# A change to a kernel

A Trainium2 kernel in raw Bass. Each change is traced through the code before it is run; then its result is given, and at the end why.

## The inputs

From the reference program:

~~~python
D_MODEL = 1024
BATCH = 1
SEQ = 256
DEPTH = 2
CHUNK = 64
Q_BLOCK = 128
NORM_EPS = 1e-6
RWKV_HEADS = 8
RWKV_HEAD_DIM = 64
RWKV_WIDTH = RWKV_HEADS * RWKV_HEAD_DIM
DECAY_LORA = 64
ICLR_LORA = 64
GATE_LORA = 128
DECAY_SCALE = math.exp(-0.5)
LNX_EPS = 64e-5
MLA_HEADS = 8
Q_LORA = 384
KV_LORA = 256
QK_NOPE = 64
QK_ROPE = 32
V_HEAD = 64
ROPE_THETA = 10000.0
D_FF = 2816
N_EXPERTS = 8
TOP_K = 2
D_FF_EXPERT = 3584
N_DENSE = (DEPTH + 1) // 2
N_MOE = DEPTH // 2
SHIFT_SIZES = (RWKV_WIDTH, RWKV_WIDTH, RWKV_WIDTH, DECAY_LORA, ICLR_LORA, GATE_LORA)
REST_SIZES = (Q_LORA, KV_LORA, QK_ROPE, D_MODEL, D_MODEL)
SHIFT_WIDTH = sum(SHIFT_SIZES)
IN_WIDTH = SHIFT_WIDTH + sum(REST_SIZES)
HEAD_DIM = 64
A_HEADS = 8
IDX_HEADS = 4
IDX_DIM = 64
TOPK_MAX = 256
B_HEADS = 4
B_VDIM = 2 * HEAD_DIM
D_A = A_HEADS * HEAD_DIM
D_B = B_HEADS * B_VDIM
FFN_HIDDEN = -(-8 * D_MODEL // (3 * 256)) * 256
EPS = 1e-6
DENSE_Q_BLOCK = 128
SPARSE_Q_BLOCK = 32
POS_OFFSET_MAX = 4096
def setup_inputs(seed=0):
    out = dict(first_inputs(seed))
    for name, value in second_inputs(seed + 1).items():
        if name != "x":
            out[name + "_2"] = value
    return out
def setup_inputs(seed=0):
    import zlib
    import numpy as np
    out = dict(_drawn_inputs(seed))
    spreads = {}
    factors = {'a0': 3.275,
     'k_k': 4.222,
     'lnx_g': 3.534,
     'lnx_b': 4.752,
     'q_norm': 7.506,
     'kv_norm': 3.501,
     'router_b': 3.096,
     'a_q_norm_2': 8.0,
     'a_k_norm_2': 8.0,
     'idx_k_norm_2': 3.684,
     'b_q_norm_2': 4.416,
     'b_k_norm_2': 4.991,
     'b_subln_2': 3.488}
    for name, (base, spread) in spreads.items():
        noise = np.random.default_rng([zlib.crc32(name.encode()), seed]).standard_normal(out[name].shape)
        drawn = base * np.exp(spread * noise) if base else spread * noise
        out[name] = __import__('jax').numpy.asarray(drawn.astype(out[name].dtype))
    for name, factor in factors.items():
        out[name] = (out[name] * factor).astype(out[name].dtype)
    return out
~~~

## The kernel

This version passes the check below. Parts that the changes do not touch are left out, as marked.

~~~python
import math
from contextlib import ExitStack
import numpy as np
import concourse.bass as bass
import concourse.mybir as mybir
F32 = mybir.dt.float32
I32 = mybir.dt.int32
ALU = mybir.AluOpType
ACT = mybir.ActivationFunctionType
AX = mybir.AxisListType
P = 128
T = 256
TT = T // P
D = 1024
KD = D // P
CHUNK = 64
NCH = T // CHUNK
HEADS = 8
RJ = 4
EPS = 1e-6
LNX_EPS = 64e-5
DECAY = math.exp(-0.5)
SHIFT_M = 14
SHIFT_W = SHIFT_M * P
FF = 2816
FF_E = 3584
EXPERTS = 8
FW = 256
SLOTS = 6
NB = 4
MLA_SCALE = 96 ** -0.5
HEAD_SCALE = 64 ** -0.5
K_SEL = 64
NEG = -1.0e30
GONE = -3.0e38
HELD = [4, 3, 2, 2, 1, 1, 1, 1]
NJ = 6
STRIP = 32
NS = NJ * P // STRIP
SPARE, PAIR = 6, 7
STATIC = [(r, m) for r, n in enumerate(HELD) for m in range(n)]
STRIPS = [(None, j) if c == 0 else STATIC[3 * j + c - 1] if 3 * j + c - 1 < len(STATIC) else
          ((None, PAIR), (None, PAIR), (None, SPARE))[3 * j + c - 1 - len(STATIC)]
          for j in range(NJ) for c in range(4)]
COPIED = [s for s, (r, q) in enumerate(STRIPS) if r is None and q >= SPARE]
SLOTS_E = NS * STRIP
NSTAT, NDYN = len(STATIC), NS - len(STATIC)
LATE = NS * STRIP - 3 * STRIP
FE = 512
# ... lines 50 to 55 stand in the diff
UNSEL = 1024.0
TWO_PI = 2 * math.pi
TWO_PI_HI = 6.28125
ROUND = 1.5 * 2 ** 23
CONST = {}
_at = 0
for _n, _w in [("ident", P), ("freq", 2), ("eps", 3), ("pick_q", 12), ("blk", P), ("eye", 64), ("strict", 64), ("incl", 64), ("lvl0t", 64), ("lvl", 6 * 64),
               ("rot96", 96), ("mla", 384), ("causal", 384), ("reset", T),
               ("tri", P), ("index", EXPERTS), ("row", STRIP), ("held", EXPERTS), ("held_rows", EXPERTS), ("steps", EXPERTS),
               ("nth_row", EXPERTS), ("strip_at", NSTAT), ("again", TT * EXPERTS)]:
    CONST[_n] = (_at, _w)
    _at += _w
NCONST = _at
NEAR = CONST["blk"][0]
MOD_NOW = 8
MODS_EARLY, MODS_SPREAD = 4, 30
def mods_after(piece):
    return mods_until(piece) - mods_until(piece - 1) if piece >= 1 else 0
def mods_ahead(q):
    return (0, 1, 2, 1)[q]
def mods_until(piece):
    return MODS_EARLY + (24 - MODS_EARLY) * min(piece, MODS_SPREAD) // MODS_SPREAD
V1 = {}
_at = 0
for _n, _w in [("ada_b0", 24), ("ada_b1", 24), ("norm_mix", 8), ("norm_ffn", 8), ("tshift_mu", 14), ("w0", 4),
               ("a0", 4), ("k_k", 4), ("k_a", 4), ("r_k", 4), ("lnx_g", 4), ("lnx_b", 4), ("q_norm", 3),
               ("kv_norm", 2), ("c", 8), ("norm_final", 8)]:
    V1[_n] = _at
    _at += _w
V2 = {}
_at = 0
for _n, _w in [("attn_norm", 8), ("ffn_norm", 8), ("gate_bias", 16), ("a_q_norm", 1), ("a_k_norm", 1),
               ("idx_k_norm", 1), ("b_q_norm", 1), ("b_k_norm", 1), ("b_subln", 1), ("diff_lambda", 4)]:
    V2[_n] = _at
    _at += _w
V2_ROWS = _at
B1_PIECES = [(256 * i, 256, [(0, P, 2 * i), (P, P, 2 * i + 1)]) for i in (6, 2, 3, 0, 1, 4, 5)]
B1_REST = [(1792, 256, [(0, P, 14), (P, P, 15)]), (2048, 256, [(0, P, 16), (P, P, 17)]),
           (2304, 160, [(0, P, 18), (64, 96, 19)])] + \
    [(2464 + 256 * i, 256, [(0, P, 20 + 2 * i), (P, P, 21 + 2 * i)]) for i in range(8)]
FILL_OPS, FILL_HALF, FILL_LEVEL = "RR", ("R", "RR"), ("MR", "MR", "MR", "MR", "M")
FILL_CHUNK, FILL_END = ("R", "RM", "RM"), "R"
LATE_MODS, LATE_LEVELS = 12, 5
FILL_ALL = FILL_OPS + "".join(FILL_HALF) + "".join(FILL_LEVEL) + 4 * "".join(FILL_CHUNK) + FILL_END
YA_AT = [[m] for m in range(8)]
GATES_AT = {"B": [[0, 1], [2, 3], [4], [5, 6], [7]], "A": [[8], [9], [10], [11], [12], [13], [14], [15], []]}
B2_PIECES = [(1536, 256, 8), (1792, 68, "idx")] + [(1860 + 256 * i, 256, 11 + 2 * i) for i in range(4)] + \
    [(256 * i, 256, 2 * i) for i in range(4)] + [(at, 256, "nat") for at in (1024, 1280, 2884, 3140)] + \
    [(3396 + 256 * i, 256, "gate") for i in range(8)]
QK_TILES = 19
HN_GROUPS = [(8, 3), (11, 4), (15, 4), (0, 4), (4, 4)]
N_VEC_FIRST, N_VEC = 16, 62
LAM_INIT = [0.8 - 0.6 * math.exp(-0.3 * l) for l in range(2)]
def constants():
    k = np.zeros((P, NCONST), np.float32)
    def put(name, a, rows=slice(0, P)):
        at, w = CONST[name]
        k[rows, at:at + w] = a
    i, j = np.arange(P)[:, None], np.arange(P)[None, :]
    put("ident", i == j)
    put("blk", i // 64 == j // 64)
    ci, cj = i % 64, np.arange(64)[None, :]
# ... lines 118 to 150 left out
    put("strip_at", np.array([STRIP * m for _, m in STATIC], np.float32)[None, :] + 0 * i)
# ... lines 152 to 163 left out
        self.before, self.per = list(self.done), per
# ... lines 165 to 168 left out
def build(nc, A, out):
    ctx = ExitStack()
    with ctx:
# ... lines 172 to 215 left out
        wide_loaded = [sem(f"wide_loaded{i}") for i in range(WIDE)]
        wide_used = [sem(f"wide_used{i}") for i in range(WIDE)]
# ... lines 218 to 331 left out
        Bn, Kn, Vn = (slot4(i).rearrange("p (a n) -> p a n", a=TT) for i in (16, 17, 18))
        bon = tiles(19, 4)
        yT, ysq = tiles(14, 4), tiles(15, 4)
        sq = h
        MV = sh[:, 0:4, :].rearrange("p (a b) t -> p a (b t)", a=TT)
        U = sh[:, 4:8, :].rearrange("p (a b) t -> p a (b t)", a=TT)
        sqk, rsk, sqa, rsy = tiles(16, 4), tiles(17, 4), tiles(0, 5), tiles(18, 4)
        rs = tiles(2, 8)
        mrg1 = tiles(12, 8)
        qraw, qsin, qrot, krot = tiles(0, 8), tiles(2, 8), tiles(4, 8), tiles(6, 8)
        mvn = slot4(8).rearrange("p (a n) -> p a n", a=TT)
        sm1, pb1, pT1 = (slot4(i)[:, 0:768].rearrange("p (b n) -> p b n", b=2) for i in (9, 10, 1))
        oT1 = tiles(15, 4)
        tmp1 = tiles(16, 4)
        kpe = tiles(17, 4)
        FT = FF // P
        hidden = tiles(0, FT)
        hidden_sums = W4[:, FT * T:2 * FT * T]
        h_sums = W4[:, 2 * FT * T:2 * FT * T + 2048].rearrange("p (i k t) -> p i k t", i=4, t=P)
        sums_at = 2 * FT * T + 2048
        weight_sums = [W4[:, sums_at + 2048 * b:sums_at + 2048 * (b + 1)] for b in range(2)]
        parts_at = sums_at + 4096
        parts = [W4[:, parts_at + 1024 * b:parts_at + 1024 * (b + 1)].rearrange("p (i t) -> p i t", t=P) for b in range(3)]
        DOWN_PARTS = [(0, 4), (8, 4), (16, 3)]
        UP_UNITS, DOWN_UNITS = 2 * (FF // FW - 1), D // FW
        UNIT_PIECES = UP_UNITS + DOWN_UNITS * len(DOWN_PARTS)
        def hidden_sums_of(j):
            k0, half = DOWN_PARTS[j]
            return hidden_sums[:, k0 * T:k0 * T + 4 * half * P].rearrange("p (i k t) -> p i k t", i=4, t=P)
        def halves_of_tokens(src, half):
            lo, hi = src[:, 0:half, :], src[:, half:2 * half, :]
            return lo[:, :, 0:P], lo[:, :, P:T], hi[:, :, 0:P], hi[:, :, P:T]
        def weight_sums_of(n, half):
            return weight_sums[n % 2][:, 0:4 * half * P].rearrange("p (i k t) -> p i k t", i=4, t=P)
        def unit_of_piece(n):
            if n < UP_UNITS:
                return n, 0, True
            unit, part = divmod(n - UP_UNITS, len(DOWN_PARTS))
            return UP_UNITS + unit, part, part == len(DOWN_PARTS) - 1
        weights_at, mod_at_slot, late_at_slot = {}, {}, {}
        late_part = [up[:, i // 2, i % 2 * T:i % 2 * T + T] for i in range(4)]
        hgT = W4[:, 0:KD * SLOTS_E].rearrange("p (k s) -> p k s", k=KD)
        y_at = KD * SLOTS_E
        wide_at = y_at + NJ * D
        wide = [ring[:, 2 * i:2 * i + 2, :].rearrange("p a n -> p (a n)") for i in range(3)] + \
            [W4[:, wide_at + 4096 * i:wide_at + 4096 * (i + 1)] for i in range(2)]
        h_nat = sg[:, 0:8, :].rearrange("p (a k) t -> p a (k t)", a=TT)
        pick_in = sh[:, 0:6, :].rearrange("p j t -> p (j t)").rearrange("p (a s) -> p a s", a=TT)
        pick_out = sh[:, 6:12, :]
        def static_slots(ap):
            return ap.rearrange("p (j i) -> p j i", i=P)[:, 0:NSTAT // 3, STRIP:P]
        def first_slots(ap):
            return ap.rearrange("p (j i) -> p j i", i=P)[:, :, 0:STRIP]
        hid_e = sg[:, 0:12, :].rearrange("p (j b) t -> p j (b t)", j=NJ)
        copies = [sg[:, 12:16, :].rearrange("p (b m) t -> p b (m t)", b=2), up]
        def hidT(j, lo, hi):
            return h[:, 2 * j:2 * j + 2, :].rearrange("p m t -> p (m t)")[:, lo:hi] if j < 4 else \
                qa[:, 2 * j - 8:2 * j - 6, :].rearrange("p m t -> p (m t)")[:, lo:hi]
        scratch, scratch_at = sg[:, 8:12, :].rearrange("p j t -> p (j t)"), [0]
        def words(n):
            at = scratch_at[0]
            scratch_at[0] += n
# ... lines 394 to 402 stand in the diff
                row = i * FE + k // 2 * P
                return [(to % WIDE, A["moe_w2"][0, bass.ds(expert, 1), row:row + P, col:col + WAYS])
                        for to, col in ((n - 1, 0), (n, WAYS))]
            w = A["moe_w1" if kind == "g" else "moe_w3"]
            return [(n % WIDE, w[0, bass.ds(expert, 1), k * P:(k + 1) * P, i * FE:(i + 1) * FE])]
        def y_of(j):
            return W4[:, y_at + j * D:y_at + (j + 1) * D]
        AREA_OF = [6, 7, 0, 1, 2, 3]
        qk, qkr = tiles(0, 20), tiles(5, 20)
        avn, bvn = (slot4(i).rearrange("p (a n) -> p a n", a=TT) for i in (10, 11))
        sq2, rs2, rtmp = sh[:, 0:4, :], sh[:, 4:8, :], sh[:, 8:12, :]
        rl = W4[:, 12 * 1024:12 * 1024 + 1536].rearrange("p (h n) -> p h n", h=4)
        sc, wk, gt, eq = (W4[:, 14 * 1024 + i * 384:14 * 1024 + (i + 1) * 384] for i in range(4))
        selm = W4[:, 14 * 1024 + 1536:14 * 1024 + 1920]
        cs_ = W4[:, 13 * 1024 + 512:13 * 1024 + 896]
        sm2, pT2 = (slot4(i)[:, 0:768].rearrange("p (b n) -> p b n", b=2) for i in (16, 17))
        pb2 = W4[:, 0:1536].rearrange("p (b n) -> p b n", b=4)
        oA2, oB2 = tiles(18, 4), tiles(19, 4)
        mrg2, tmp2 = tiles(12, 8), tiles(14, 4)
        xg, sqg = tiles(18, 8), sg[:, 0:8, :]
        picked, placed, unpicked = words(16), words(16), words(16)
        keys, ranks, ids, key_of, left, most, more, need = (words(8) for _ in range(8))
        upto, before, base, nth_at, nth_rank = (words(8) for _ in range(5))
        ahead, expert_of, taken, nth, keyed = (table(EXPERTS, EXPERTS) for _ in range(5))
        spread = words(TT * EXPERTS * EXPERTS).rearrange("p (a r e) -> p a r e", a=TT, e=EXPERTS)
        spread_dyn = words(TT * NDYN * EXPERTS).rearrange("p (a r e) -> p a r e", a=TT, e=EXPERTS)
        dyn_of, dyn_at = table(NDYN, EXPERTS), words(NDYN)
        by_rank, weight_of = table(TT, EXPERTS), table(TT, EXPERTS)
        in_static, in_dyn = table(TT, NSTAT), table(TT, NDYN)
        weight_static, weight_dyn, total = table(TT, NSTAT), table(TT, NDYN), words(TT)
        tied, nth_tied, certain = words(16), words(16), words(2)
        assert scratch_at[0] <= 1024
        logit_parts = sg[:, 12, :]
        router = dict(lg=lambda a: small[:, 32 + 8 * a:40 + 8 * a], m8=lambda a: small[:, 48 + 8 * a:56 + 8 * a],
                      e=lambda a: small[:, 64 + 8 * a:72 + 8 * a], comb=lambda a: small[:, 104 + 8 * a:112 + 8 * a],
                      sel=lambda a: picked[:, 8 * a:8 * a + 8], pos=lambda a: placed[:, 8 * a:8 * a + 8])
        def attention_plan(tag):
            if tag[0] == "mla":
                return sm1, pb1, pT1, oT1, c("mla"), MLA_SCALE, 8, 1
            if tag[0] == "A":
                return sm2, pb2, pT2, oA2, selm, HEAD_SCALE, 8, 1
            return sm2, pb2, pT2, oB2, c("causal"), HEAD_SCALE, 4, 2
        block = ctx.enter_context(nc.Block())
        @block.tensor
        def _(pe):
            reg, count, next_of, read_out, full, stepped = counts_of("pe")
            banks, beside, slots = Turns(NB), ([3], [0] * 4), Turns(SLOTS)
            release, wide_release = [], []
            def mm(o, lhsT, rhs, start=True, stop=True, last=False, skip=False):
                ins = nc.tensor.matmul(o, lhsT, rhs, start=start, stop=stop, skip_group_check=skip)
                if wide_release and not last:
                    ins.then_inc(wide_used[wide_release.pop(0)], 1)
                elif release and not last:
                    ins.then_inc(ring_used[release.pop(0)], 1)
                return ins
            def take(key):
                b, k, per = used_banks[key] = banks.next()
                if k or per:
                    pe.wait_ge(drained[b], count(k, per))
                return bank[b], filled[b]
            def take_beside(key, among=range(4)):
                at, used = beside
# ... lines 465 to 493 left out
            def sumsq(tag, groups, src=sq, take=take):
                pe.wait_ge(squared, next_of("squared"))
                for g, js in enumerate(groups):
                    t, f = take(tag + (g,))
                    contract(t[:, 0:T], len(js), lambda k: ones[:, :], lambda k: src[:, js[k], :]).then_inc(f, 1)
            def sums(tag, mat, n, src, take=take):
                for g in range(0, n, 2):
                    w = min(2, n - g)
                    t, f = take(tag + (g // 2,))
                    mm(t[:, 0:w * T], mat, src[:, g:g + w, :], last=True).then_inc(f, 1)
# ... lines 504 to 519 left out
            def attention(tag, q_of, k_of, v_of, rows, take_scores, beside=None, first=None):
                sm, pb, pT, oT, mask, scale, n, comps = attention_plan(tag)
                def scores(us):
                    ts = [take_scores(tag + ("s", u)) for u in us]
                    for (t, _), u in zip(ts, us):
# ... lines 525 to 583 left out
            def column_sums(t, k, src, by, final=False):
                for a in range(TT):
                    ins = mm(t[:, a:a + 1], src[:, k, a * P:(a + 1) * P], by, False, final, last=final, skip=True)
# ... lines 587 to 641 left out
            def project_tile(tag, kt, src, at, held):
# ... lines 643 to 647 left out
                contract(t[:, 0:T], kt, lambda k: w(k, m * P, m * P + P), lambda k: src[:, k, :]).then_inc(f, 1)
                if m == 16 // kt - 1:
                    release.append(s)
            def project(tag, kt, src, pair=None, parts=None, mods=0):
                def part(at, k):
                    if parts and at == 0:
                        pe.wait_ge(parts, next_of("merged"))
                    return src[:, k, :]
# ... lines 656 to 698 left out
            def seven_products(key, parts_of, unit, behind=None):
                (a, full_a), (b, full_b) = take_at(key + ("a",), 2 * (unit % 4)), (None, None)
                for part, (n, half, src, sums, ready) in enumerate(parts_of):
# ... lines 702 to 706 left out
                    B11, B12, B21, B22 = halves_of_tokens(src, half)
# ... lines 708 to 731 left out
            def hand_mods(n):
                for _ in range(n):
                    s, k, _ = slots.next()
# ... lines 735 to 778 left out
            def experts(norm):
# ... lines 780 to 821 left out
                def weights(n, s):
                    w = wide[n % WIDE]
# ... lines 824 to 829 left out
                for n, (kind, i, k) in enumerate(PIECES):
# ... lines 831 to 836 left out
                    pe.wait_ge(wide_loaded[n % WIDE], (n // WIDE + 1) * 16 * EXPERTS)
                    for j in range(NJ):
                        key = ("e" + kind, i, j) if kind != "d" else ("ed", i, k, j)
                        if first:
                            if kind == "d" and k == 0:
                                if i == CHUNKS_E - 1:
# ... lines 843 to 856 left out
                    wide_release.append(n % WIDE)
# ... lines 858 to 866 left out
                for j in range(NJ):
                    pe.wait_ge(*read_out(("ed", CHUNKS_E - 1, 6, j)))
                for m in range(KD):
                    if m == 4:
                        for j in range(NJ):
                            pe.wait_ge(*read_out(("ed", CHUNKS_E - 1, 7, j)))
# ... lines 873 to 912 left out
            for l in range(2):
# ... lines 914 to 926 left out
                def fill(text):
                    for what in text:
                        if what == "R":
                            rest_tile()
                        elif not l and mods_at[0] < LATE_MODS:
                            s, k, _ = slots.next()
# ... lines 933 to 958 left out
                for _, n, ms in B1_PIECES:
# ... lines 960 to 984 left out
                def turned(name, src, a):
                    t, f = take((name, l, a))
                    for j in range(RJ):
                        ins = nc.tensor.transpose(t[:, j * P:(j + 1) * P], src[:, j, a * P:(a + 1) * P], ident)
# ... lines 989 to 1180 left out
            for l in range(2):
# ... lines 1182 to 1223 left out
                for _, n, kind in B2_PIECES:
# ... lines 1225 to 1290 left out
        def _(act):
# ... lines 1292 to 1310 left out
            def root_of_logs(keys, buf):
                for key, _ in keys:
                    act.wait_ge(*read_out(key))
                at = sum(w for _, w in keys)
# ... lines 1315 to 1395 left out
            def fast_ffn(key, squares, mods=False):
# ... lines 1397 to 1402 left out
                for n in range(UP_UNITS + DOWN_UNITS):
                    unit, to = key + ("unit", n), parts[n % 3]
# ... lines 1405 to 1412 left out
                    fn(to[:, 7, :], psum_of(unit + ("a",))[:, 0:P], ACT.Copy).then_inc(first_copied, one("first_copied"))
# ... lines 1414 to 1417 left out
                    if n < UP_UNITS and n % 2 == 0:
                        act.wait_ge(*read_out(unit + ("b",)))
                        fn(to[:, 0:4, :], to[:, 0:4, :], ACT.Silu).then_inc(silu_ready, 1)
# ... lines 1421 to 1439 left out
            for l in range(2):
# ... lines 1441 to 1483 left out
                for i, m in enumerate([at for _, _, ms in B1_PIECES for _, _, at in ms]):
# ... lines 1485 to 1555 left out
                        fn(sqa[:, :, :], qa[:, 0:5, :], ACT.Square).then_inc(squared, one("squared"))
                    drain_rest(1)
                    if ch == 1:
                        root([(("qa", l, 0), 1)], rs, 384)
                        root([(("qa", l, 1), 1)], rs[:, 1:2, :], 256)
                drain_rest(1)
                for hd in range(4):
                    act.wait_ge(*full(("q", l, hd)))
                    nc.scalar.activation(qraw[0:96, hd, :], psum_of(("q", l, hd))[0:96, 0:T], ACT.Copy
                                         ).then_inc(reader_of(("q", l, hd)), 1)
                act.wait_ge(*read_out(("ymean", l, 1)))
                fn(ysq[:, :, :], yT[:, :, :], ACT.Square).then_inc(squared, one("squared"))
                for hd in range(4, 8):
                    act.wait_ge(*full(("q", l, hd)))
                    nc.scalar.activation(qraw[0:96, hd, :], psum_of(("q", l, hd))[0:96, 0:T], ACT.Copy
                                         ).then_inc(reader_of(("q", l, hd)), 1)
                    if hd == 7:
                        if l == 0:
                            mod_copy(0, 1)
                        root_by_log([(("yvar", l, 0), 2), (("yvar", l, 1), 2)], rsy, 64, 1)
                for hd in range(8):
                    half = slice(64 * (hd % 2), 64 * (hd % 2) + 64)
                    act.wait_ge(*full(("kn_", l, hd // 2)))
                    ins = nc.scalar.activation(krot[0:64, hd, :], psum_of(("kn_", l, hd // 2))[half, 0:T], ACT.Copy)
                    if hd % 2:
                        ins.then_inc(reader_of(("kn_", l, hd // 2)), 1)
                def latent_values(hd):
                    if hd < TT:
                        act.wait_ge(*full(("vn_", l, hd)))
                        nc.scalar.activation(mvn[:, hd, :], psum_of(("vn_", l, hd))[:, 0:512], ACT.Copy
                                             ).then_inc(reader_of(("vn_", l, hd)), 1)
                attention(("mla", l), latent_values)
                if l == 0:
                    scale_mods(0, 3)
                projected_squares("wo", l, (lambda: scale_mods(3, MODS_EARLY)) if l == 0 else None)
                column_roots(("n2", l, 0), 0)
                shift_h(mod[:, 0:8])
                if l == 0:
                    fast_ffn(("ffn", 0), True, True)
                else:
                    act.wait_ge(*full(("logit_parts",)))
                    fn(logit_parts, psum_of(("logit_parts",))[:, 0:T], ACT.Identity, bias=rt[:, KD * STRIP:KD * STRIP + 1]
                       ).then_inc(reader_of(("logit_parts",)), 1)
                    for a in range(TT):
                        for g in range(2):
                            act.wait_ge(*full(("hnat", a, g)))
                            fn(h_nat[:, a, g * 512:(g + 1) * 512], psum_of(("hnat", a, g))[:, 0:512], ACT.Copy
                               ).then_inc(reader_of(("hnat", a, g)), 1)
                    act.wait_ge(logits_ready, next_of("logits_ready"))
                    for a in range(TT):
                        ins = fn(router["e"](a), router["lg"](a), ACT.Exp, bias=small[:, 24 + a:25 + a])
                    ins.then_inc(router_exp, one("router_exp"))
                    act.wait_ge(*full(("lam",)))
                    nc.scalar.activation(small[:, 4:8], psum_of(("lam",))[:, 0:4], ACT.Exp
                                         ).then_inc(reader_of(("lam",)), 1)
                    act.wait_ge(ids_ready, 1)
                    expert = []
                    def load_behind(p):
                        n = p + WIDE
                        if n >= len(PIECES):
                            return
# ... lines 1617 to 1630 stand in the diff
                        act.wait_ge(*full(("static", k)))
                        fn(static_slots(hgT[:, k, :]), psum_of(("static", k))[:, 0:NSTAT * STRIP].rearrange(
                            "p (j i) -> p j i", i=3 * STRIP), ACT.Copy).then_inc(reader_of(("static", k)), 1)
                    for k in range(KD):
                        t = psum_of(("dynamic", k))
                        act.wait_ge(*full(("dynamic", k)))
                        fn(first_slots(hgT[:, k, :]), t[:, 0:NJ * STRIP].rearrange("p (j i) -> p j i", i=STRIP), ACT.Copy)
                        fn(hgT[:, k, LATE:], t[:, NJ * STRIP:NDYN * STRIP], ACT.Copy).then_inc(reader_of(("dynamic", k)), 1)
                        if k:
                            load_behind(k - 1)
                    act.wait_ge(weighted, next_of("weighted"))
                    def copy_hidden(i, j):
                        act.wait_ge(*full(("eht", i, j)))
                        fn(hidT(j, 0, FE), psum_of(("eht", i, j)), ACT.Copy).then_inc(reader_of(("eht", i, j)), 1)
                    for p, (kind, i, k) in enumerate(PIECES):
                        if kind == "g" and k == KD - 1:
# ... lines 1647 to 1657 stand in the diff
                        if kind == "g" and i == 2 and k == KD - 1:
                            for q in range(3):
# ... lines 1660 to 1665 stand in the diff
                square_pair(p)
                fn(sqg[:, 2 * p:2 * p + 2, :], xg[:, 2 * p:2 * p + 2, :], ACT.Square).then_inc(x_squared, one("x_squared"))
            for k in (6, 7):
                act.wait_ge(x_ready, next_of("x_ready"))
                fn(sq[:, k, :], x[:, k, :], ACT.Square).then_inc(x_squared, one("x_squared"))
                fn(sqg[:, k, :], xg[:, k, :], ACT.Square).then_inc(x_squared, one("x_squared"))
            column_roots(("m1", 0, 0), 0, 2)
            column_roots(("nf", 0), 4)
            for l in range(2):
                if l:
                    column_roots(("m1", l, 0), 0)
                def head_squares(i):
                    g, n = HN_GROUPS[i]
                    fn(sq2[:, 0:n, :], qk[:, g:g + n, :], ACT.Square).then_inc(squared, one("squared"))
                def head_roots(i):
                    g, n = HN_GROUPS[i]
                    if i:
                        act.wait_ge(headscaled, len(HN_GROUPS) * l + i)
                    root_by_log([(("hn", l, g, j), min(2, n - 2 * j)) for j in range((n + 1) // 2)], rs2, 64, 0)
                def between(u):
                    if u == 2:
                        act.wait_ge(*read_out(("tr", l, 10)))
                        head_squares(0)
                    elif u == 5:
                        head_roots(0)
                    elif u == 8:
                        act.wait_ge(*read_out(("tr", l, 14)))
                        head_squares(1)
                    elif u == 9:
                        head_roots(1)
                    elif u == 11:
                        for hd in range(4):
                            act.wait_ge(*full(("idx", l, hd)))
                            nc.scalar.activation(rl[:, hd, :], psum_of(("idx", l, hd))[:, 0:384], ACT.Relu, scale=HEAD_SCALE
                                                 ).then_inc(reader_of(("idx", l, hd)), 1)
                    elif u == 12:
                        act.wait_ge(*read_out(("tr", l, 18)))
                        head_squares(2)
                    elif u == 13:
                        head_roots(2)
                    elif u == 16:
                        act.wait_ge(*read_out(("tr", l, 3)))
                        head_squares(3)
                    elif u == 18:
                        head_roots(3)
                    elif u == 20:
                        act.wait_ge(*read_out(("tr", l, 7)))
                        head_squares(4)
                    elif u == 22:
                        head_roots(4)
                def gate_copies(tag, hd):
                    for m in GATES_AT[tag][hd + 1]:
                        act.wait_ge(*full(("gt", l, m)))
                        fn(sg[:, m, :], psum_of(("gt", l, m))[:, 0:T], ACT.Identity, bias=col2(l, "gate_bias", m)
                           ).then_inc(reader_of(("gt", l, m)), 1)
                def beside_b(hd):
                    if hd != 1:
                        gate_copies("B", hd - 2 if hd else -1)
                def beside_a(hd):
                    if hd != 1:
                        gate_copies("A", hd - 2 if hd else -1)
                    if hd == 3:
# ... lines 1728 to 1735 left out
                for _, n, kind in B2_PIECES:
# ... lines 1737 to 1787 left out
        def _(dve):
# ... lines 1789 to 1931 left out
            def token_sums(dst, src, half):
                B11, B12, B21, B22 = halves_of_tokens(src, half)
# ... lines 1934 to 1958 left out
            def add_half(n, width):
                s, _ = mod_at_slot[n]
# ... lines 1961 to 1964 left out
                to = ring[:, s, 0:width] if width > 256 else mod_part[n]
                ins = tt(to, ring[:, s, 0:width], ring[:, s, width:2 * width], ADD)
# ... lines 1967 to 1971 left out
            def fast_ffn(key, add_to_x, mods=False):
                loaded = {}
                def weights(n):
                    _, part, _ = unit_of_piece(n)
# ... lines 1976 to 1988 left out
                def middle_sums(n):
                    A11, A12, A21, A22, S, _, _ = weights(n)
# ... lines 1991 to 1994 left out
                def last_sum(n):
                    A11, A12, A21, A22, S, _, _ = weights(n)
                    dve.wait_ge(dve_step, loaded[n])
                    tt(S[:, 3], A12, S[:, 1], SUB).then_inc(weight_sums_ready, one("weight_sums_ready"))
                def from_first_bank(u):
                    unit, to = key + ("unit", u), parts[u % 3]
                    bank_a = psum_of(unit + ("a",)).rearrange("p (i t) -> p i t", t=P)
                    dve.wait_ge(first_copied, next_of("first_copied"))
                    tt(to[:, 0:6:5, :], to[:, 7:8, :].to_broadcast([P, 2, P]), bank_a[:, 1:3, :], ADD).then_inc(dve_step, 1)
                    dve.wait_ge(dve_step, stepped())
                    tt(to[:, 4, :], to[:, 5, :], bank_a[:, 3, :], ADD).then_inc(reader_of(unit + ("a",)), 1)
                def seventh_product(u):
                    unit, to = key + ("unit", u), parts[u % 3]
# ... lines 2008 to 2010 left out
                    tt(to[:, 3:7:3, :], to[:, 4:6, :], bank_b[:, 0:P].unsqueeze(1).to_broadcast([P, 2, P]), ADD).then_inc(dve_step, 1)
                    loaded["seventh"] = stepped()
                def other_quarters(u):
                    unit, to = key + ("unit", u), parts[u % 3]
                    dve.wait_ge(dve_step, loaded["seventh"])
                    tt(to[:, 1:3, :], to[:, 4:7:2, :], psum_of(unit + ("b",))[:, P:3 * P].rearrange("p (i t) -> p i t", t=P),
                       ADD).then_inc(reader_of(unit + ("b",)), 1)
                def gated(u):
                    _, k, _ = gates.next()
# ... lines 2020 to 2041 left out
                for m in range(2):
                    dve.wait_ge(*full(key + (0, m)))
                    _, k, _ = gates.next()
# ... lines 2045 to 2047 left out
                for n in range(UNIT_PIECES):
                    u, _, final = unit_of_piece(n)
# ... lines 2050 to 2095 left out
            def to_static(dst, src):
                at = 0
                for r, n in enumerate(HELD):
                    if n > 1:
                        V.tensor_copy(dst[:, :, at:at + n], src[:, :, r:r + 1].to_broadcast([P, TT, n]))
                        at += n
                V.tensor_copy(dst[:, :, at:NSTAT], src[:, :, EXPERTS - (NSTAT - at):EXPERTS])
# ... lines 2103 to 2650 left out
        def _(sp_):
            reg, count, next_of, read_out, full, stepped = counts_of("sp")
            slots, wide_until = Turns(SLOTS), {}
            def load(src, kc, n):
                s, k, per = slots.next()
                if k or per:
                    sp_.wait_ge(ring_used[s], k + reg[0] * per if per else k)
                if s in wide_until:
                    sp_.wait_ge(wide_used[s // 2], wide_until.pop(s))
                sp_.dma_start(ring[:, s, 0:kc * n].rearrange("p (c n) -> p c n", c=kc), src).then_inc(ring_loaded[s], 16)
            def rows(w):
                return w.rearrange("(c p) n -> p c n", p=P)
            def matrix(w, kt, mods=0):
                n = 2048 // kt
                for q in range(D // n):
                    if mods:
                        next_modulation(mods_ahead(q))
                    load(rows(w)[:, :, q * n:(q + 1) * n], kt, n)
            handed = [0]
            def next_modulation(n):
                for _ in range(n):
                    i, q = divmod(handed[0], 12)
                    modulation(1, i, q, q + 1)
                    handed[0] += 1
            def modulation(l, i, first=0, last=12):
                for q in range(first, last):
                    load(rows(A["ada_w"][l, i])[:, :, q * 256:(q + 1) * 256], 8, 256)
            def fast_ffn(w1, w3, w2, mods=False):
                def begin_mods(piece_):
                    if mods and mods_after(piece_):
                        next_modulation(mods_after(piece_))
                for q in range(FF // FW):
                    for half, w in enumerate((w1, w3)):
                        load(rows(w)[:, :, q * FW:(q + 1) * FW], KD, FW)
                        begin_mods(2 * q + half)
                for g in range(DOWN_UNITS):
                    for j, (k0, half) in enumerate(DOWN_PARTS):
                        load(rows(w2)[:, k0:k0 + 2 * half, g * FW:(g + 1) * FW], 2 * half, FW)
                        begin_mods(2 + UP_UNITS + g * len(DOWN_PARTS) + j)
            for l in range(2):
                if l == 0:
                    modulation(0, 0, 0, MOD_NOW)
                for i, (at, n, _) in enumerate(B1_PIECES):
                    if l == 0 and i == 3:
                        modulation(0, 0, MOD_NOW)
                    load(rows(A["w_in"][l])[:, :, at:at + n], 8, n)
                tile, mods = 0, 0
                for what in FILL_ALL:
                    if what == "R":
                        if tile % 2 == 0:
                            at, n, _ = B1_REST[tile // 2]
                            load(rows(A["w_in"][l])[:, :, at:at + n], 8, n)
                        tile += 1
                    elif not l and mods < LATE_MODS:
                        modulation(0, 1, mods, mods + 1)
                        mods += 1
                for half in range(2):
                    load(rows(A["w_qb"][l])[:, :, half * 384:half * 384 + 384], 3, 384)
                load(rows(A["w_kvb"][l]), 2, 1024)
                matrix(A["rwkv_out"][l], 4)
                matrix(A["mla_out"][l], 4)
                matrix(A["w_o"][l], 8, 0 if l else MODS_EARLY)
                if l == 0:
                    fast_ffn(A["ffn_w1"][0], A["ffn_w3"][0], A["ffn_w2"][0], True)
                else:
                    sp_.wait_ge(ids_ready, next_of("ids_ready"))
                    def number(r):
# ... lines 2718 to 2727 stand in the diff
                        elif n >= WIDE:
# ... lines 2729 to 2735 stand in the diff
                    for half in range(SLOTS):
                        wide_until[half] = -(-(len(PIECES) - half // 2) // WIDE)
            for l in range(2):
                for at, n, kind in B2_PIECES:
                    load(rows(A["w_in_2"][l])[:, :, at:at + n], 8, n)
                matrix(A["w_up_b_2"][l], 4)
                matrix(A["w_up_a_2"][l], 4)
                matrix(A["w_out_2"][l], 8)
                w = A["w_ffn_in_2"][l]
                fast_ffn(w[:, 0:FF], w[:, FF:2 * FF], A["w_ffn_out_2"][l])
        @block.gpsimd
        def _(pool):
            def vector_in(v, row, src, n=P, col=0):
                r = src.shape[0] if len(src.shape) == 2 else 1
                pool.dma_start(vrow[row:row + r, v, col:col + n],
                               src if len(src.shape) == 2 else src.unsqueeze(0)
                               ).then_inc(vectors_in if v else vectors_first, 16)
            pool.wait_ge(vectors_zeroed, 1)
            tiled = lambda a: a.rearrange("(c p) -> c p", p=P)
            for l in range(2):
                vector_in(l, V1["ada_b0"], tiled(A["ada_b"][l, 0]))
                vector_in(l, V1["ada_b1"], tiled(A["ada_b"][l, 1]))
                for name in ("norm_mix", "norm_ffn", "tshift_mu", "w0", "a0", "k_k", "k_a", "lnx_g", "lnx_b", "q_norm",
                             "kv_norm"):
                    vector_in(l, V1[name], tiled(A[name][l]))
                vector_in(l, V1["r_k"], A["r_k"][l].rearrange("(c q) n -> c (q n)", q=2))
                vector_in(l, V1["c"], tiled(A["c"][0]))
                vector_in(l, V1["norm_final"], tiled(A["norm_final"]))
            for l in range(2):
                for name in ("attn_norm", "ffn_norm", "gate_bias", "b_subln"):
                    vector_in(2, l * V2_ROWS + V2[name], tiled(A[name + "_2"][l]))
                for name in ("a_q_norm", "a_k_norm", "idx_k_norm", "b_q_norm", "b_k_norm"):
                    for col in (0, 64):
                        vector_in(2, l * V2_ROWS + V2[name], A[name + "_2"][l], 64, col)
                vector_in(2, l * V2_ROWS + V2["diff_lambda"], A["diff_lambda_2"][l], 64)
            for l in range(2):
                if l:
                    b, k, _ = used_banks["g", 0, 3]
                    pool.wait_ge(filled[b], k + 1)
                    pool.wait_ge(mod_summed, sent["mod_summed"])
                pool.dma_start(up[0:64, 0, :], A["w_up"][l]).then_inc(up_in, 16)
                pool.dma_start(up[64:128, 0, :], A["a_up"][l]).then_inc(up_in, 16)
                pool.dma_start(up[:, 1, :], A["g_up"][l]).then_inc(up_in, 16)
                if not l:
                    pool.wait_ge(router_zeroed, 1)
                    pool.dma_start(rt[:, 0:KD * STRIP].rearrange("p (c n) -> p c n", c=KD)[:, :, 0:EXPERTS],
                                   A["router_w"][0].rearrange("(c p) n -> p c n", p=P)).then_inc(router_in, 16)
                    pool.dma_start(rt[0:EXPERTS, KD * STRIP:KD * STRIP + 1], A["router_b"].rearrange("o n -> n o")
                                   ).then_inc(router_in, 16)
            pool.wait_ge(strips_known, 1)
            way = [pool.value_load(place_ids[0:1, EXPERTS + q:EXPERTS + q + 1], min_val=0, max_val=EXPERTS - 1)
                   for q in (SPARE, PAIR)]
            for n in range(len(PIECES)):
                pool.wait_ge(wide_loaded[n % WIDE], (n // WIDE + 1) * 16 * EXPERTS)
                if n > 1:
                    pool.wait_ge(wide_used[(n - 2) % WIDE], (n - 2) // WIDE + 1)
                for b in (1, 0):
                    ins = pool.tensor_copy(copies[n % 2][:, b, :], wide[n % WIDE][:, bass.ds(way[b] * WAYS, WAYS)])
                ins.then_inc(copied, 1)
            for l in range(2):
                for part, (g, n) in enumerate(HN_GROUPS):
                    pool.wait_ge(headscaled, len(HN_GROUPS) * l + part + 1)
                    for i in range(0, n, 2):
                        w = min(2, n - i)
                        for to, at in ((0, 32), (32, 0), (64, 96), (96, 64)):
                            ins = pool.tensor_copy(rtmp[to:to + 32, i:i + w, :], qk[at:at + 32, g + i:g + i + w, :])
# ... lines 2802 to 2825 left out
~~~

## The check

Each version is built for the chip and then run in the instruction-level simulator with its race detector on. The run must end, and the outputs must be finite and agree with the reference within bounds. A version can fail by a data race, a semaphore race, a deadlock, NaN or inf, wrong values, a read of memory that it has not written, or a refusal by the build. The simulator fills memory that was never written with NaN and refuses most reads of bytes that still belong to an earlier tile.

## Change 1, to the kernel above

~~~diff
--- before.py
+++ after.py
@@ -50,6 +50,7 @@
 CHUNKS_E = FF_E // FE
 WIDE = 5
 WAYS = 512
+SP_RANKS = 4
 PHASES = [("g", 0), ("u", 0)] + [(kind, i - (kind == "d")) for i in range(1, CHUNKS_E) for kind in "gdu"] + \
     [("d", CHUNKS_E - 1)]
 PIECES = [(kind, i, k) for kind, i in PHASES for k in range(KD)]
@@ -394,9 +395,6 @@
             return scratch[:, at:at + n]
         def table(r, e):
             return words(r * e).rearrange("p (r e) -> p r e", e=e)
-        def by_act(n):
-            kind, _, k = PIECES[n]
-            return n >= WIDE and (k // 2 if kind == "d" else k) % 2 == 1
         def expert_columns(n, expert):
             kind, i, k = PIECES[n]
             if kind == "d":
@@ -1617,14 +1615,12 @@
                         kind, _, k = PIECES[n]
                         if p == 0 or k == 0:
                             expert[:] = [act.value_load(place_ids[0:1, r:r + 1], min_val=0, max_val=EXPERTS - 1)
-                                         for r in range(EXPERTS)]
-                        if not by_act(n):
-                            return
+                                         for r in range(SP_RANKS, EXPERTS)]
                         act.wait_ge(wide_used[n % WIDE], n // WIDE)
                         if kind == "d" and k % 2 == 0:
                             return
-                        for r in range(EXPERTS):
-                            for to, src in expert_columns(n, expert[r]):
+                        for r in range(SP_RANKS, EXPERTS):
+                            for to, src in expert_columns(n, expert[r - SP_RANKS]):
                                 act.dma_start(wide[to][:, r * WAYS:(r + 1) * WAYS], src.rearrange("o p n -> p (o n)")
                                               ).then_inc(wide_loaded[to], 16)
                     for k in range(KD):
@@ -1647,11 +1643,9 @@
                             for j in range(NJ):
                                 act.wait_ge(*full(("eg", i, j)))
                                 fn(hid_e[:, j, :], psum_of(("eg", i, j)), ACT.Silu).then_inc(reader_of(("eg", i, j)), 1)
-                        if kind == "d" and i == CHUNKS_E - 1 and k == 0:
+                        if kind == "u" and i == CHUNKS_E - 1 and k == KD - 1:
                             for j in range(NJ):
                                 copy_hidden(i, j)
-                        if p >= KD - 1:
-                            load_behind(p)
                         if kind == "g" and i and k in (1, 2, 3):
                             copy_hidden(i - 1, 2 * k - 2)
                             copy_hidden(i - 1, 2 * k - 1)
@@ -1660,6 +1654,8 @@
                                 act.wait_ge(*full(("picks", q)))
                                 fn(pick_out[:, 2 * q:2 * q + 2, :], psum_of(("picks", q)).rearrange("p (j t) -> p j t", t=T),
                                    ACT.Copy).then_inc(reader_of(("picks", q)), 1)
+                        if p >= KD - 1:
+                            load_behind(p)
             table_of_roots()
             for p in range(3):
                 act.wait_ge(x_ready, next_of("x_ready"))
@@ -2718,10 +2714,8 @@
                         return sp_.value_load(place_ids[0:1, r:r + 1], min_val=0, max_val=EXPERTS - 1)
                     expert = [number(r) for r in range(EXPERTS)]
                     for n, (kind, i, k) in enumerate(PIECES):
-                        if n and k == 0:
-                            expert = [number(r) for r in range(EXPERTS)]
-                        if by_act(n):
-                            continue
+                        if n == WIDE or n and k == 0:
+                            expert = [number(r) for r in range(SP_RANKS)]
                         if n < SLOTS // 2:
                             for half in (2 * n, 2 * n + 1):
                                 sp_.wait_ge(ring_used[half], slots.done[half])
@@ -2729,7 +2723,7 @@
                             sp_.wait_ge(wide_used[n % WIDE], n // WIDE)
                         if kind == "d" and k % 2 == 0:
                             continue
-                        for r in range(EXPERTS):
+                        for r in range(EXPERTS if n < WIDE else SP_RANKS):
                             for to, src in expert_columns(n, expert[r]):
                                 sp_.dma_start(wide[to][:, r * WAYS:(r + 1) * WAYS], src.rearrange("o p n -> p (o n)")
                                               ).then_inc(wide_loaded[to], 16)
~~~

### Trace

1. The diff, in its order.
 - `SP_RANKS = 4` is a new constant. `by_act` is removed.
 - `load_behind` on the Activation queue now loads ranks 4..7 of every piece n >= 5. It used to load all 8 ranks of selected pieces. It touches `wide_used`, `wide_loaded`, `place_ids` and the `wide` buffers.
 - `copy_hidden(6, j)` moves from piece ("d",6,0) to piece ("u",6,7). It touches the `eht` banks and `hidT`.
 - `load_behind(p)` moves behind the `eht` and `picks` copies.
 - SP loads 8 ranks for n < 5, then ranks 0..3. Its numbers are reloaded at n == 5.

2. Sizes. `CHUNKS_E` = 3584/512 = 7. `PHASES` has 2 + 18 + 1 = 21 entries, so there are 168 pieces. The order is g0 u0, g1 d0 u1, ..., g6 d5 u6, d6. Piece 159 is ("u",6,7), and 160..167 are ("d",6,k).

3. Do all eight ranks arrive? For n = 0..4, SP loops over `range(EXPERTS)` with eight numbers. At n = 5 the condition `n == WIDE` gives four numbers, and the loop takes r = 0..3. On Activation, p = 0 gives n = 5. There `expert` gets ranks 4..7, indexed `expert[r - SP_RANKS]` = 0..3. Columns r*512 to (r+1)*512 are disjoint between the queues and cover 0..4095. At each k == 0, both queues refresh before any return or continue. Each list is long enough.

4. Counts. PE and Pool wait for `(n // WIDE + 1) * 16 * EXPERTS`, 128 per round. Round 0 has eight SP DMAs. Round 1, piece 5 on slot 0, has 4 + 4 DMAs, 256 in all. For "d", an even k loads nothing and an odd k loads slots (n-1)%5 and n%5 with one DMA per rank on each queue, so again 8 per slot. For n = 161 these are slots 0 and 1. The last pair, 166 and 167, fills slots 1 and 2.

5. Can a later round help meet an earlier wait, now that two queues raise one semaphore? Both queues wait `wide_used[n % WIDE] >= n // WIDE` for every n, the even d pieces included, before the pair is issued. That increment comes from PE after its own wait for the slot's full count. So no round m+1 increment can start before all eight DMAs of round m have posted. The Trainium skill's DMA page warns that in-flight DMAs sharing a semaphore make an intermediate value meaningless; these waits ask for the complete total of everything that can be in flight. The warning is met.

6. Can a DMA overwrite a slot still being read? `mm` attaches the `wide_used` increment to a matmul after `wide_release.append`, thus to the next piece's first eligible matmul. The TensorE page says matmuls complete in program order. Pool also reads `wide`; the PE wait on `copied` is among the omitted lines, and this protection predates the split. The new ACT wait uses the same value as SP's for the same slot.

7. Does waiting at every p create a cycle? The release of piece p needs the first matmul of piece p+1. In the `dynamic` loop, `load_behind(k - 1)` follows the copy of `hgT` k. At k = 1 it waits for piece 0 (p = 0, n = 5), so piece 1 needs `hgT` 1, already copied. At k = 2, a new wait, piece 2 needs `hgT` 2, also copied, and the bank increment has been issued before the wait. At k = 7 it waits for piece 6, needing `hgT` 7. How far PE runs ahead in `dynamic` tiles is left out; the old code already waited at k = 1, 3, 5, 7 in the same position, and the even trips stand in the same relation.

8. Main loop, p = 7 ("g",0,7): Silu drains all `eg` banks, then the wait needs piece 8's first matmul, which may need those banks. They are drained first. Middle trip, g3: at k = 1, `copy_hidden(2,0)` and `(2,1)` come before the new wait, whose release is in piece 2; any `eht` transposes for j = 2, 3 standing in front of it get their banks. At k = 3, the copies of j = 4, 5 precede the wait likewise. At k = 7, the release is the first matmul of ("d",2,0), which reads `hidT`; all six copies were made at k = 1..3. With the old position of `load_behind`, the k = 1 wait could precede needed copies; the move removes that.

9. Picks: at ("g",2,7) the new wait needs ("d",1,0) to begin. PE may produce picks just before it and need their banks drained. The pick copies now stand ahead of `load_behind(p)`, so ACT does not withhold them.

10. Last transition. At p = 159, `load_behind` looks at n = 164, k = 4. Formerly it returned there; now it waits for piece 159, released by ("d",6,0)'s first eligible matmul, which needs `hidT` of chunk 6. Would ACT block before copying? No: `copy_hidden(6, j)` now runs at ("u",6,7), before that wait. Its own wait needs the `eht` tiles which PE handles under `kind == "d" and k == 0`. If PE first waits for piece 160's weights, those were issued with n = 161 at p = 156. So PE can reach the transposes, ACT can copy, and the matmul can start.

11. Does that earlier copy overwrite `hidT` while d5 reads it? The copy waits `full(("eht", 6, j))`. PE produces that after d5 and u6, and matmuls complete in order, so d5 has finished reading.

12. d and u phases otherwise have no ACT copies PE must await; `ed` banks are read elsewhere. For p >= 163, n >= 168 returns. SP cannot be blocked by ACT beyond PE's progress: piece n needs ACT's load at p = n-5, itself needing only piece n-4 (its first matmul), loaded earlier. For a d pair, piece n-1 is loaded at p = n-5, needing piece n-4 < n-1. No cycle.

13. Ring reuse: `wide_until` is ceil(168/5), ceil(167/5), ceil(166/5) = 34 for slots 0..2. Slots 0..2 receive 34 pieces each (last 165, 166, 167), so later SP loads wait for all ACT writes too.

14. Legality: the ACT DMAs are plain copies of the same shape and source form as before. The value loads per engine shrink except SP's one extra set of four at n = 5. No memory is added. Whether an omitted line still names `by_act` cannot be seen; both printed callers are edited.

15. Weighing. The riskiest new access is the ACT wait on every piece, most of all at p = 159. It is closed by the moved `copy_hidden` and by `load_behind` standing after it. Shared `wide_loaded` rounds are closed by `wide_used` on both queues. The residual risk is PE's unseen lookahead in the `dynamic` loop. The forecast is that the version passes.

Verdict before the run: it passes the check (chance of passing: 87 in 100).

### Result

The version passed the check.

## Why change 1 passed

A near version deadlocked:

~~~text
DeadlockException: Deadlock detected!
simulate(): machine quiescent with 15 timeline(s) still parked — deadlock:
  Core 0: PE waits for ACT, ACT waits for PE.
  Core 0: PE is stuck at I-6726 (Matmult, kernel.py:770): drained4 (Sem124) is 16 and must be >= 17. ACT I-16789 (Activation, kernel.py:1292) would add 1, but comes 1 instruction after I-16788, where ACT is stuck; 45 more instructions would add to it.
  Core 0: ACT is stuck at I-16788 (EventSemaphore, just before kernel.py:1292): wide_used2 (Sem148) is 9 and must be >= 10. PE I-6733 (Matmult, kernel.py:450) would add 1, but comes 5 instructions after I-6726, where PE is stuck; 24 more instructions would add to it.
[cut]
~~~

From that version to this one:

~~~diff
--- before.py
+++ after.py
@@ -1644,9 +1644,7 @@
                                 act.wait_ge(*full(("eg", i, j)))
                                 fn(hid_e[:, j, :], psum_of(("eg", i, j)), ACT.Silu).then_inc(reader_of(("eg", i, j)), 1)
-                        if kind == "d" and i == CHUNKS_E - 1 and k == 0:
+                        if kind == "u" and i == CHUNKS_E - 1 and k == KD - 1:
                             for j in range(NJ):
                                 copy_hidden(i, j)
-                        if p >= KD - 1:
-                            load_behind(p)
                         if kind == "g" and i and k in (1, 2, 3):
                             copy_hidden(i - 1, 2 * k - 2)
@@ -1657,4 +1655,6 @@
                                 fn(pick_out[:, 2 * q:2 * q + 2, :], psum_of(("picks", q)).rearrange("p (j t) -> p j t", t=T),
                                    ACT.Copy).then_inc(reader_of(("picks", q)), 1)
+                        if p >= KD - 1:
+                            load_behind(p)
             table_of_roots()
             for p in range(3):
@@ -2715,5 +2715,5 @@
                     expert = [number(r) for r in range(EXPERTS)]
                     for n, (kind, i, k) in enumerate(PIECES):
-                        if n == WIDE:
+                        if n == WIDE or n and k == 0:
                             expert = [number(r) for r in range(SP_RANKS)]
                         if n < SLOTS // 2:
~~~

The place most easily broken is piece 47, `("g", 2, 7)`. `load_behind(47)` takes n = 52, so ACT waits for `wide_used[2]` >= 10. Slot 2's tenth release belongs to piece 47 itself. `mm` issues it from `wide_release` only once PE goes on.

The near version called `load_behind(p)` ahead of the `picks` copies. Its message shows exactly this: `wide_used2` is 9 and must be >= 10, and ACT's next instruction, I-16789, would raise `drained4` to the 17 that PE's I-6726 needs. PE's release, I-6733, comes 5 instructions later. I-16789 is likely the first `picks` copy; the message gives only the line of `fn`, and PE's line is not printed.

Here `load_behind(p)` stands after those copies, so ACT drains the banks before it waits.

The same reasoning covers p = 159: n = 164 waits for piece 159's release, which likely comes behind the last `eht` tiles. `copy_hidden(6, j)` now comes at `("u", 6, 7)`, before that wait. The near run stopped before this point, so its old placement there is not run.

The deciding rule comes from the code and the message: ACT's in-order stream must issue every drain that PE needs on its way to a release before ACT waits for that release. SP's reload of the expert numbers plays no part.

On a chip. No chip run of this version is shown, and a pass in the simulator leaves that open.

The trace in hindsight. The forecast was right. Step 9 decided it: it placed the wait at `("g",2,7)`, its release at `("d",1,0)`, and the pick copies ahead. Step 15 ranks p = 159 as riskiest, while the near run stopped earlier, at p = 47; step 10's reasoning for p = 159 remains sound. Step 8's worry about the old order at k = 1 did not bite in the near run at p = 17 and p = 41, both passed before p = 47. The pass settles, for the simulator, the lookahead in the `dynamic` loop left open in steps 7 and 15. Steps 6, 7, 9, 10 and 11 rest partly on left-out PE lines, as does step 14 on other uses of `by_act`.

To carry over. When a load helper on a compute queue starts waiting at every piece for a release by the matmul engine, list the bank drains which that engine needs before the release and check that they stand ahead of the wait, above all at phase ends with extra tiles.
